# A change to a kernel

A Trainium2 kernel in raw Bass. Each change is traced through the code before it is run; then its result is given, and at the end why.

## The inputs

From the reference program:

~~~python
D_MODEL = 1024
BATCH = 1
SEQ = 512
DEPTH = 2
DEC_BATCH = 8
DEC_SEQ = 8
PAST_LEN = 1024
PAGE_SIZE = 128
N_META = 16
N_BRANCH = 4
BRANCH_W = 256
D_FF = 2816
CONV_C = 256
CONV_K = 31
RET_HEADS = 4
RET_DK = 64
RET_DV = 64
GLA_HEADS = 4
GLA_DK = 32
GLA_DV = 64
GLA_RANK = 16
GLA_TAU = 16.0
DIFF_HEADS = 4
DIFF_HD = 32
DIFF_VD = 2 * DIFF_HD
REL_BUCKETS = 32
REL_MAX_DIST = 128
CHUNK = 128
Q_BLOCK = 128
ROPE_BASE = 10000.0
EPS = 1e-6
IN_SIZES = (CONV_C, CONV_C,
            RET_HEADS * RET_DK, RET_HEADS * RET_DK, RET_HEADS * RET_DV, RET_HEADS * RET_DV,
            GLA_HEADS * GLA_DK, GLA_HEADS * GLA_DK, GLA_HEADS * GLA_DV, GLA_HEADS * GLA_DV, GLA_RANK,
            DIFF_HEADS * 2 * DIFF_HD, DIFF_HEADS * 2 * DIFF_HD, DIFF_HEADS * DIFF_VD,
            N_BRANCH * D_MODEL)
N_IN = sum(IN_SIZES)
kernel_name = "hybrid_gated_branch_decoder_step"
~~~

The reference program's inputs, by name, type and shape:

~~~text
x_prompt: float32 [1, 512, 1024]
x_sample: float32 [8, 8, 1024]
cache_k: float32 [2, 80, 128, 4, 64]
cache_v: float32 [2, 80, 128, 4, 64]
page_table: int32 [8, 8]
state_ret: float32 [2, 8, 4, 64, 64]
state_gla: float32 [2, 8, 4, 32, 64]
state_conv: float32 [2, 8, 30, 256]
meta_tokens: float32 [16, 1024]
rel_bias: float32 [32, 4]
norm_ffn1: float32 [2, 1024]
ffn1_gate: float32 [2, 1024, 2816]
ffn1_up: float32 [2, 1024, 2816]
ffn1_down: float32 [2, 2816, 1024]
norm_mix: float32 [2, 1024]
w_in: float32 [2, 1024, 7184]
b_in: float32 [2, 7184]
conv_w: float32 [2, 31, 256]
conv_b: float32 [2, 256]
conv_ln_g: float32 [2, 256]
conv_ln_b: float32 [2, 256]
ret_gn: float32 [2, 4, 64]
gla_alpha_w: float32 [2, 16, 128]
gla_alpha_b: float32 [2, 128]
gla_gn: float32 [2, 4, 64]
q_norm: float32 [2, 32]
k_norm: float32 [2, 32]
lam_q1: float32 [2, 32]
lam_k1: float32 [2, 32]
lam_q2: float32 [2, 32]
lam_k2: float32 [2, 32]
diff_subln: float32 [2, 64]
w_branch: float32 [2, 4, 256, 1024]
w_out: float32 [2, 1024, 1024]
norm_ffn2: float32 [2, 1024]
ffn2_gate: float32 [2, 1024, 2816]
ffn2_up: float32 [2, 1024, 2816]
ffn2_down: float32 [2, 2816, 1024]
~~~

## The kernel

This version passes the check below. Parts that the changes do not touch are left out, as marked.

~~~python
from contextlib import ExitStack
import math
import numpy as np
import concourse.bass as bass
from concourse import mybir
F32 = mybir.dt.float32
F32R = mybir.dt.float32r
U32 = mybir.dt.uint32
I32 = mybir.dt.int32
ALU = mybir.AluOpType
ACT = mybir.ActivationFunctionType
AX_X = mybir.AxisListType.X
ds = bass.ds
P = 128
D, FF, DEPTH = 1024, 2816, 2
KD, KF = D // P, FF // P
NB, NT = 8, 8
META, SEQ = 16, 512
TS = NB * NT
T = TS + META + SEQ
HALF = T // 2
LP = META + SEQ
PAST, PAGE = 1024, 128
PAGES = PAST // PAGE
POOL = NB * PAGES * 5 // 4
H = 4
CK = 31
EPS = 1e-6
ATT_SCALE = 32 ** -0.5
NEG = -1e30
RING = 4
WINDOWS = 5
U_FFN1, U_DOWN1 = 0, 2 * KF
U_MIX = U_DOWN1 + 24
U_GATES = U_MIX + 24
U_OUT = U_GATES + 40
U_FFN2 = U_OUT + 8
U_DOWN2 = U_FFN2 + 2 * KF
UNITS = U_DOWN2 + 24
QUADS = UNITS // RING
DOWN_BLOCKS = (8, 8, KF - 16)
V_COLS = (1024, 1792, 2832)
Z_COLS = (2320, 2448, 2576, 2704, 512, 640, 768, 896, 1536, 1664, 1280, 1408, 2048, 2176,
# ... lines 44 to 49 stand in the diff
P_GB = P_ZB + NZ + 1
P_CW = P_GB + 32
P_CB, P_LG, P_LB = P_CW + 2 * CK, P_CW + 2 * CK + 2, P_CW + 2 * CK + 4
# ... lines 53 to 57 left out
NP_ = P_AW + P
CONSTS = 6
REL = PAST + NT
# ... lines 61 to 72 left out
def split_cols(ap):
    return ap.rearrange("p (h t) -> p h t", h=2)
def build(nc, h_in, wstream, wlow, params, vbias, cache_k, cache_v, page_table, st_ret, st_gla,
# ... lines 76 to 80 left out
    with ExitStack() as ctx:
# ... lines 82 to 92 left out
        x_hi = keep("x_hi", [P, KD, T], F32R)
        x_lo = keep("x_lo", [P, KD, T], F32R)
# ... lines 95 to 106 left out
        prm = keep("prm", [P, NP_ - P])
        ones = keep("ones", [P, 3, P])
        ident = keep("ident", [P, P])
        coef = keep("coef", [P, 8])
# ... lines 111 to 114 left out
        TB = 4 * T
        Z = place("Z", [P, NZ, T], F32, arena)
        V = place("V", [P, WINDOWS, 768], F32, arena + NZ * TB)
        od = place("od", [P, 2, T], F32, arena + NZ * TB + 15360)
        work = arena + NZ * TB + 15360 + 2 * TB
        GL = V[96:112, 0, 0:T]
        def area(name, shape, offset, dt=F32):
            size = 4 * int(np.prod(shape[1:]))
            assert offset % 32 == 0 and work + offset + size <= arena_end, (name, offset, size)
            return place(name, shape, dt, work + offset)
        kpage = area("kpage", [P, 2, PAGES, 2 * P], 0)
        vpage = area("vpage", [P, 2, PAGES, 256], 16384)
        low_raw = area("low_raw", [P, 8, P], 32768)
        low_hi = area("low_hi", [P, 8, P], 36864, F32R)
        low_lo = area("low_lo", [P, 8, P], 40960, F32R)
        vb = area("vb", [P, 768], 45056)
        s_bias = area("s_bias", [P, PAST + NT], 32768)
# ... lines 132 to 139 stand in the diff
        p_bias = area("p_bias", [P, H, LP], 0)
        p_prob = area("p_prob", [P, 2, 2, LP], 8448)
# ... lines 142 to 149 left out
        seqs = area("seqs", [P, NB], 33920)
        ss = area("ss", [P, 2, NB, P], 33984)
# ... lines 152 to 163 left out
        g_vm = area("g_vm", [P, NB, 256], 22272)
# ... lines 165 to 168 left out
        g_ss = area("g_ss", [P, NB, 256], 39552)
        aw = area("aw", [P, P], 47744)
        g_seqs = area("g_seqs", [P, NB], 48256)
        g_ql = Z[:, 0:2, :]
        g_kl = Z[:, 2:4, :]
        g_b = Z[:, RK, :]
# ... lines 175 to 181 stand in the diff
        branch_tiles = [Z[:, CG, :], Z[:, CG + 1, :], Z[:, RQ, :], Z[:, RQ + 1, :],
                        Z[:, GQ, :], Z[:, GQ + 1, :], od[:, 0, :], od[:, 1, :]]
# ... lines 184 to 192 left out
        assert (2 * KD + 6) * TB <= NZ * TB + 15360
        ps = ctx.enter_context(nc.psum_tensor("ps", [P, 8, 512], F32))
        def pair(p):
            return ps[:, 2 * p:2 * p + 2, 0:HALF]
# ... lines 197 to 204 left out
        units_multiplied = sem("units_multiplied")
# ... lines 206 to 226 left out
        def msem(name):
            cleared.append(sem(name))
            return cleared[-1]
        v_products, v_ready, z_ready = msem("v_products"), msem("v_ready"), msem("z_ready")
        low_loaded, low_high, low_split, low_product = (msem(n) for n in ("low_loaded", "low_high", "low_split", "low_product"))
        vector_chain, scalar_chain = msem("vector_chain"), msem("scalar_chain")
        vb_loaded, attn_tables_loaded, lam_ready = msem("vb_loaded"), msem("attn_tables_loaded"), msem("lam_ready")
        lam_products, lam_sums, lam_exps = msem("lam_products"), msem("lam_sums"), msem("lam_exps")
        keys_loaded = [msem(f"keys_loaded_{i}") for i in range(2)]
        values_loaded = [msem(f"values_loaded_{i}") for i in range(2)]
        qk_squared, qk_summed, qk_root, qk_normed = (msem(n) for n in ("qk_squared", "qk_summed", "qk_root", "qk_normed"))
        queries_placed = msem("queries_placed")
        sample_scores, sample_max, sample_exp, sample_scaled, sample_turned, sample_pt, sample_pv, sample_copied, sample_placed = (
            msem("sample_" + n) for n in ("scores", "max", "exp", "scaled", "turned", "pt", "pv", "copied", "placed"))
        prompt_bias_loaded = msem("prompt_bias_loaded")
        prompt_scores, prompt_max, prompt_exp, prompt_attn, prompt_turned, prompt_pt, prompt_pv, prompt_evac = (
            msem("prompt_" + n) for n in ("scores", "max", "exp", "attn", "turned", "pt", "pv", "evac"))
        ret_tables_loaded = msem("ret_tables_loaded")
        rope_swapped, rope_turned, ret_scaled, ret_blocks, ret_keys, ret_scores, ret_decayed, ret_mixed, ret_evac, ret_update, ret_state = (
            msem(n) for n in ("rope_swapped", "rope_turned", "ret_scaled", "ret_blocks", "ret_keys", "ret_scores",
                              "ret_decayed", "ret_mixed", "ret_evac", "ret_update", "ret_state"))
        ret_spread, ret_s_update, ret_s_state = msem("ret_spread"), msem("ret_s_update"), msem("ret_s_state")
        gla_tables_loaded = msem("gla_tables_loaded")
        alpha_product, alpha_log, gla_summed, gla_exp_b, gla_diff, gla_exp_last, gla_scaled, gla_blocks, gla_keys = (
            msem(n) for n in ("alpha_product", "alpha_log", "gla_summed", "gla_exp_b", "gla_diff", "gla_exp_last",
                              "gla_scaled", "gla_blocks", "gla_keys"))
        lvl_diff, lvl_exp, lvl_ready, lvl_scores, lvl_taken = (msem("level_" + n) for n in ("diff", "exp", "ready", "scores", "taken"))
        gla_mixed, gla_evac, gla_update, gla_state, gla_spread, gla_s_update, gla_s_state = (
            msem("gla_" + n) for n in ("mixed", "evac", "update", "state", "spread", "s_update", "s_state"))
# ... lines 256 to 261 stand in the diff
        mixers_stored = msem("mixers_stored")
        gate_tanh, branch_products, branch_taken, merged_steps, merged_high, merged_ready = (
            msem(n) for n in ("gate_tanh", "branch_products", "branch_taken", "merged_steps", "merged_high", "merged_ready"))
        nums = [s.num for s in cleared]
# ... lines 266 to 271 stand in the diff
        MIXER_STORES = 10
        POOL_LOADS = ((vb_loaded, 1), (low_loaded, 1), (attn_tables_loaded, 9), (prompt_bias_loaded, 1),
                      (ret_tables_loaded, 8), (gla_tables_loaded, 6), (conv_loaded, 2))
        block = ctx.enter_context(nc.Block())
        @block.sync
        def _(sp):
            def load_unit(quad, slot):
                sp.wait_ge(weights_low, 4 * quad + slot + 1)
                sp.dma_start(w_raw[:, slot, :, :], wstream[ds(4 * quad + slot, 1)].rearrange("a p (k m) -> (a p) k m", k=8)
                             ).then_inc(weights_loaded[slot], 16)
            def load_quads(l, first, count):
                with sp.Fori(0, count) as i:
                    for s in range(RING):
                        load_unit(l * QUADS + first + i, s)
            def load_pages(l, b, cache, room, loaded):
                for pg in range(PAGES):
                    page = sp.value_load(pages[0:1, b * PAGES + pg:b * PAGES + pg + 1], min_val=0, max_val=POOL - 1)
                    sp.dma_start(room[:, b % 2, pg, :], cache[ds(l * POOL + page, 1)].rearrange("a p n -> (a p) n")).then_inc(loaded[b % 2], 16)
# ... lines 290 to 293 left out
            with sp.Fori(0, DEPTH) as l:
                load_quads(l, 1, U_MIX // RING)
                sp.wait_ge(mixers_open, l + 1)
# ... lines 297 to 315 stand in the diff
            sp.wait_ge(residual_added, 4 + 24 * DEPTH)
            sp.dma_start(y_out, hT[:, :, :]).then_inc(y_stored, 16)
            sp.wait_ge(y_stored, 16)
            for s in range(RING):
                sp.wait_ge(weights_loaded[s], 16 * (DEPTH * QUADS + 1))
        @block.gpsimd
        def _(pl):
            pl.dma_start(prm[:, :], params[0][:, 0:NP_ - P]).then_inc(params_loaded, 16)
            pl.dma_start(pages[:, :], page_table).then_inc(consts_loaded, 16)
            pl.dma_start(ones[:, :, :], c_ones).then_inc(consts_loaded, 16)
            pl.dma_start(ident[:, :], c_ident).then_inc(consts_loaded, 16)
            pl.dma_start(coef[:, 0:2], c_coef).then_inc(consts_loaded, 16)
# ... lines 328 to 337 left out
            with pl.Fori(0, DEPTH) as l:
# ... lines 339 to 342 left out
                pl.dma_start(vb[:, :], vbias[ds(l, 1)].to_broadcast([P, 768])).then_inc(vb_loaded, 16)
                pl.dma_start(low_raw[:, :, :], wlow[ds(l, 1)].rearrange("a p (k m) -> (a p) k m", k=8)).then_inc(low_loaded, 16)
# ... lines 345 to 351 stand in the diff
                                  ap=[[RL, 16], [1, PAST + NT]])
                    pl.dma_start(s_bias[t:P - NT + t + 1:NT, :], src).then_inc(attn_tables_loaded, 16)
                pl.dma_start(new_mask[:, :, :], c_newmask).then_inc(attn_tables_loaded, 16)
                pl.wait_ge(qk_normed, 4)
                pl.dma_start(k_out[ds(l, 1)].rearrange("a p j t -> (a p) j t"), Z[:, DK:DK + 2, :]).then_inc(mixers_stored, 16)
                pl.dma_start(v_out[ds(l, 1), 0:80, 0:1].rearrange("a p w n -> (a p) (w n)"), V[0:80, 0, 512:768]).then_inc(mixers_stored, 16)
                pl.dma_start(v_out[ds(l, 1), :, 1:WINDOWS].rearrange("a p w n -> (a p) w n"), V[:, 1:WINDOWS, 512:768]).then_inc(mixers_stored, 16)
                pl.wait_ge(conv_rows, 4)
                pl.wait_ge(conv_gated, 3)
                pl.dma_start(conv_out[ds(l, 1)].rearrange("a p j r -> (a p) j r"), ue_p[:, :, LP:LP + CK - 1]).then_inc(mixers_stored, 16)
                for j in range(2):
                    pl.dma_start(convs_out[ds(l, 1), :, j:j + 1].rearrange("a p j b r -> (a p) (j b) r"),
                                 ue_s[:, j, :, NT:NT + CK - 1]).then_inc(mixers_stored, 16)
# ... lines 365 to 404 left out
        def _(act):
            def split_high(quad, slot):
                act.wait_ge(weights_loaded[slot], 16 * quad + 16)
                act.wait_ge(units_multiplied, 4 * quad + slot + 1)
                act.activation(w_hi[:, slot, :, :], w_raw[:, slot, :, :], ACT.Copy).then_inc(weights_high, 1)
            def unit_done(quad, slot):
                act.wait_ge(units_multiplied, 4 * quad + slot + 1 + RING)
            def inverse_root(room, sums, width, done):
                link(act.activation(split_cols(room), sums, ACT.Ln, bias=EPS, scale=1.0 / width))
                act.activation(room, room, ACT.Exp, scale=-0.5).then_inc(done, 1)
# ... lines 415 to 441 left out
            def residual(l, r0, first, units, gain):
                with act.Fori(0, 2) as i:
                    for j in range(4):
                        r = l * 24 + r0 + i * 4 + j
                        for u in range(units):
                            pos = j * units + u
                            quad = l * QUADS + first // RING + i * units + pos // RING
                            if u == units - 1:
                                act.wait_ge(residual_added, r + 1 + 4)
                                act.wait_ge(squares_summed, r + 7)
                            split_high(quad + 1, pos % RING)
                        m = i * 4 + j
                        square_and_split(hT[:, ds(m, 1), :], tmp[:, j % 2:j % 2 + 1, :],
                                         None if gain is None else prm[:, ds(m + gain, 1)], x_hi[:, ds(m, 1), :])
            chain = [0]
            def link(ins):
# ... lines 458 to 507 stand in the diff
                def exps(x):
                    n = META if x < H else P
                    ns = META + P * (x // H)
                    act.wait_ge(prompt_max, x + 1)
# ... lines 512 to 517 stand in the diff
                    if x + 1 < len(steps):
                        exps(x + 1)
# ... lines 520 to 523 left out
                    if j:
                        link(act.activation(p_turn[:, x % 2, 0:j * P], ps[:, 4 + x % 2, 0:j * P], ACT.Copy))
                    act.activation(p_meta[64:64 + META, x % 2, 0:n], ps[0:META, 6, 0:n], ACT.Copy).then_inc(prompt_pt, 1)
                    if h % 2:
                        c0, n = (TS, META) if j == 0 else window(j)
                        act.wait_ge(prompt_pv, x + 1)
                        act.activation(od[:, h // 2, c0:c0 + n], ps[:, 7, 0:n], ACT.Copy).then_inc(prompt_evac, 1)
# ... lines 531 to 604 left out
            def gates(l):
                with act.Fori(0, 2) as i:
                    for mm in range(4):
                        m = i * 4 + mm
                        for n in range(5):
                            pos = mm * 5 + n
                            quad, slot = l * QUADS + U_GATES // RING + i * 5 + pos // RING, pos % RING
# ... lines 612 to 622 left out
            for m in range(KD):
# ... lines 624 to 627 left out
                square_and_split(hT[:, m, :], tmp[:, m % 2, :], prm[:, P_GAIN + m:P_GAIN + m + 1], x_hi[:, m, :])
                if m % 2:
                    act.wait_ge(weights_loaded[m // 2], 16)
                    act.activation(w_hi[:, m // 2, :, :], w_raw[:, m // 2, :, :], ACT.Copy).then_inc(weights_high, 1)
            act.wait_ge(bias_row_stored, 16)
            with act.Fori(0, DEPTH) as l:
                norm(l, 0)
                gate_up(l, 0, U_FFN1)
# ... lines 636 to 642 stand in the diff
                head_norms()
                branches()
# ... lines 645 to 652 left out
        def _(pe):
            def products(p, slot, blocks, k0, xh, xl, start=True, stop=True, wh=None, wl=None):
                wh = w_hi[:, slot, :, :] if wh is None else wh
                wl = w_lo[:, slot, :, :] if wl is None else wl
                for k in range(blocks[0], blocks[1]):
                    for n, (wp, xp) in enumerate(((wh, xh), (wl, xh), (wh, xl))):
                        for half in range(2):
                            mm = pe.matmul(ps[:, 2 * p + half, 0:HALF], wp[:, k, :],
                                           xp[:, k0 + k - blocks[0], half * HALF:(half + 1) * HALF],
                                           start=start and k == blocks[0] and n == 0,
                                           stop=stop and k == blocks[1] - 1 and n == 2)
                return mm
            def unit_ready(quad, slot):
                pe.wait_ge(weights_low, 4 * quad + slot + 1 + RING)
            def sum_tile(p, mat, tile, start=True, stop=True):
                for half in range(2):
                    mm = pe.matmul(ps[:, 2 * p + half, 0:HALF], mat, tile[:, half * HALF:(half + 1) * HALF], start=start, stop=stop)
                return mm
# ... lines 671 to 674 left out
            def gate_up(l, f, first):
                pe.wait_ge(x_ready, l * 24 + 8 * (2 * f + 1))
                pe.sem_inc(phases_entered, 1)
                with pe.Fori(0, KF // 2) as i:
                    for j in range(2):
                        quad = l * QUADS + first // RING + i
                        pe.wait_ge(hidden_made, l * 2 * KF + f * KF + i * 2 + j + 1)
                        for part in range(2):
                            unit_ready(quad, 2 * j + part)
                            if j + part == 2:
                                pe.wait_ge(log_ready, l * 3 + 2 * f + 1)
                            products(2 * j + part, 2 * j + part, (0, 8), 0, x_hi, x_lo).then_inc(units_multiplied, 1)
            def residual(l, r0, first, blocks, xh, xl):
                units = len(blocks)
                with pe.Fori(0, 2) as i:
                    for j in range(4):
                        pe.wait_ge(residual_added, l * 24 + r0 + i * 4 + j + 1)
                        for u in range(units):
                            pos = j * units + u
# ... lines 694 to 699 stand in the diff
                pe.wait_ge(x_ready, l * 24 + 16)
                for g in range(3):
                    s0 = 2 * g % RING
                    for w in range(WINDOWS):
                        c0, n = window(w)
                        idx = WINDOWS * g + w
                        if w == 0:
                            unit_ready(l * QUADS + U_MIX // RING + 2 * g // RING, s0 + 1)
                        if idx >= 8:
                            pe.wait_ge(v_ready, idx - 7)
                        for k in range(KD):
                            for m, (xp, wp) in enumerate(((x_hi, w_hi), (x_hi, w_lo), (x_lo, w_hi))):
                                mm = pe.matmul(ps[0:n, idx % 8, 0:256], xp[:, k, c0:c0 + n], wp[:, s0:s0 + 2, k, :],
# ... lines 713 to 736 stand in the diff
                        pe.wait_ge(sample_max, p)
                    for b2 in range(2):
                        pe.wait_ge(keys_loaded[b2], 16 * PAGES * (p + 1))
                        for j in range(2):
                            r0 = 64 * b2 + 32 * j
                            q = qbd[:, j, 2 * p + b2, :]
                            for half in range(2):
# ... lines 744 to 764 stand in the diff
                    j, h = steps[x]
                    c0, n = (TS, META) if j == 0 else window(j)
# ... lines 767 to 769 left out
                    for i in range(2):
                        r0 = 32 * (2 * (h % 2) + i)
                        q = Z[r0:r0 + 32, DQ + h // 2, c0:c0 + n]
                        k = Z[r0:r0 + 32, DK + h // 2, TS:TS + ns]
                        mm = pe.matmul(ps[0:n, 2 * i, 0:min(ns, 512)], q, k[:, 0:min(ns, 512)], start=True, stop=True)
# ... lines 775 to 780 stand in the diff
                for x, (j, h) in enumerate(steps):
                    n = META if j == 0 else P
# ... lines 783 to 793 left out
                    r0 = 64 * (h % 2)
# ... lines 795 to 929 left out
            def gates(l):
                pe.wait_ge(hn_log_ready, 7)
                pe.sem_inc(phases_entered, 1)
                with pe.Fori(0, 2) as i:
                    for mm_ in range(4):
                        m = i * 4 + mm_
                        for n in range(5):
                            pos = mm_ * 5 + n
                            quad, slot = l * QUADS + U_GATES // RING + i * 5 + pos // RING, pos % RING
# ... lines 939 to 942 left out
                            else:
                                pe.wait_ge(br_split, 8)
                                for b in range(4):
                                    pe.wait_ge(gate_tanh, m * 4 + b + 1)
                                    last = products(b, slot, (2 * b, 2 * b + 2), 2 * b, br_hi, br_lo)
                                    last.then_inc(*((branch_products, 1) if b < 3 else (units_multiplied, 1)))
                pe.wait_ge(merged_ready, KD)
                pe.drain().then_inc(mixers_left, 1)
            pe.sem_inc(units_multiplied, RING)
# ... lines 952 to 957 left out
            with pe.Fori(0, DEPTH) as l:
                norm(l, 0)
                gate_up(l, 0, U_FFN1)
                pe.wait_ge(hidden_ready, l * 2 * KF + KF)
                pe.sem_inc(phases_entered, 1)
# ... lines 963 to 969 stand in the diff
                head_norms()
                gates(l)
# ... lines 972 to 978 left out
        def _(v):
            def split_low(quad, slot):
                v.wait_ge(weights_high, 4 * quad + slot + 1)
                v.tensor_tensor(w_lo[:, slot, :, :], w_raw[:, slot, :, :], w_hi[:, slot, :, :].bitcast(F32), ALU.subtract).then_inc(weights_low, 1)
            def unit_done(quad, slot):
                v.wait_ge(units_multiplied, 4 * quad + slot + 1 + RING)
# ... lines 985 to 1029 left out
            def residual(l, r0, first, units, scale, gain):
                with v.Fori(0, 2) as i:
                    for j in range(4):
                        r = l * 24 + r0 + i * 4 + j
                        m = i * 4 + j
                        for u in range(units):
                            pos = j * units + u
                            quad, slot = l * QUADS + first // RING + i * units + pos // RING, pos % RING
# ... lines 1038 to 1054 left out
            def project(l):
# ... lines 1056 to 1058 left out
                for g in range(3):
                    for w in range(WINDOWS):
                        n = window(w)[1]
                        idx = WINDOWS * g + w
                        quad = l * QUADS + U_MIX // RING + 2 * g // RING
                        if w < WINDOWS - 1:
                            v.wait_ge(v_products, 4 * g + w + 1)
                        else:
                            unit_done(quad, 2 * g % RING + 1)
                        v.tensor_tensor(V[0:n, w, 256 * g:256 * g + 256], ps[0:n, idx % 8, 0:256], vb[0:n, 256 * g:256 * g + 256], ALU.add).then_inc(v_ready, 1)
                    for s in range(2):
# ... lines 1070 to 1085 stand in the diff
                v.scalar_tensor_tensor(coef[:, 5:6], coef[:, 1:2], coef[:, 4:5], coef[:, 0:1], ALU.mult, ALU.add)
                link(v.memset(qbd[:, :, :, :], 0.0))
                v.wait_ge(qk_normed, 4)
                for j in range(2):
                    for g in range(4):
# ... lines 1091 to 1102 stand in the diff
                        v.wait_ge(sample_turned, p)
                    link(v.tensor_tensor_reduce(out=s_prob[:, 0:PAST], in0=ps[:, 0:2, :].rearrange("p b c -> p (b c)"), in1=s_bias[:, 0:PAST],
                                                scale=ATT_SCALE, scalar=-3e38, op0=ALU.add, op1=ALU.max, accum_out=coef[:, 7:8]))
                    link(v.tensor_tensor_reduce(out=s_prob[:, PAST:PAST + TS], in0=ps[:, 2, 0:TS], in1=new_bias[:, p, :],
                                                scale=ATT_SCALE, scalar=coef[:, 7:8], op0=ALU.add, op1=ALU.max, accum_out=coef[:, 6:7]))
                    v.tensor_scalar(coef[:, 6:7], coef[:, 6:7], -1.0, None, ALU.mult).then_inc(sample_max, 1)
                    v.wait_ge(sample_exp, p + 1)
# ... lines 1110 to 1116 stand in the diff
                        for j in range(2):
# ... lines 1118 to 1123 stand in the diff
            def conv_inputs():
                for j in range(2):
                    v.wait_ge(conv_tanh, j + 1)
                    v.scalar_tensor_tensor(glu[:, j, :], Z[:, CG + j, :], 1.0, Z[:, CA + j, :], ALU.add, ALU.mult).then_inc(conv_gated, 1)
                v.wait_ge(conv_gated, 2)
                v.memset(ue_p[:, :, 0:CK - 1], 0.0).then_inc(conv_gated, 1)
            def conv_taps(first, end):
                if first == 0:
                    v.wait_ge(conv_rows, 4)
                    v.wait_ge(conv_gated, 3)
                for n in range(first, end):
                    k, j, part = taps[n]
                    tap = prm[:, P_CW + CK * j + k:P_CW + CK * j + k + 1]
                    if part:
                        src = ue_p[:, j, k:k + LP]
                        dst = Z[:, CG + j, TS:T]
                    else:
                        src = ue_s[:, j, :, k:k + NT]
                        dst = Z[:, CG + j, 0:TS].rearrange("p (b t) -> p b t", b=NB)
                    if k == 0:
                        v.tensor_scalar(dst, src, tap, prm[:, P_CB + j:P_CB + j + 1], ALU.mult, ALU.add).then_inc(conv_steps, 1)
                    else:
                        v.wait_ge(conv_steps, n - 3)
                        v.scalar_tensor_tensor(dst, src, tap, dst, ALU.mult, ALU.add).then_inc(conv_steps, 1)
            def attention_prompt():
                steps = [(j, h) for j in range(WINDOWS) for h in range(H)]
                def biased(x):
# ... lines 1151 to 1157 left out
                    for i in range(2):
                        src = ps[0:n, 2 * i:2 * i + 2, :].rearrange("p b c -> p (b c)")[:, 0:ns]
                        ins = v.tensor_tensor_reduce(out=p_prob[0:n, x % 2, i, 0:ns], in0=src, in1=p_bias[0:n, h, LP - P - t0:LP - P - t0 + ns],
# ... lines 1161 to 1166 stand in the diff
                for x, (j, h) in enumerate(steps):
                    n = META if j == 0 else P
# ... lines 1169 to 1174 left out
                    link(v.tensor_tensor(sums[:, 1:2], sums[:, 1:2], coef[0:n, 4:5], ALU.mult))
# ... lines 1176 to 1180 left out
            def retention():
# ... lines 1182 to 1184 left out
                for t in range(4):
                    a, b = rtmp[:, t % 2, 0, :], rtmp[:, t % 2, 1, :]
                    scale = 1.0 if t < 2 else 64 ** -0.5
# ... lines 1188 to 1409 left out
            with v.Fori(0, DEPTH) as l:
                gate_up(l, 0, U_FFN1)
# ... lines 1412 to 1418 stand in the diff
                head_norms()
                branches()
# ... lines 1421 to 1424 left out
def constants():
    f = np.float32
    col = np.arange(T)
    pos = np.where(col < TS, PAST + col % NT, col - TS).astype(np.int32)
# ... lines 1429 to 1471 left out
    ones = np.stack([(b[:, None] == b[None, :]) for b in block_of], axis=1).astype(f)
# ... lines 1473 to 1475 left out
    part = row // 8 % 2
    coef = np.stack([part == 0, part == 1], axis=1).astype(f)
# ... lines 1478 to 1480 left out
def tiles_of(w, c0=0, n=None):
    n = w.shape[1] if n is None else n
    w = w[:, c0:c0 + n]
    return w.reshape(w.shape[0] // P, P, n // P, P).transpose(2, 1, 0, 3)
# ... lines 1485 to 1492 left out
def layouts(a):
# ... lines 1494 to 1497 left out
    units = []
    low = np.zeros((DEPTH, P, 8, P), f)
    prm = np.zeros((DEPTH + 1, P, NP_), f)
    vb = np.zeros((DEPTH, 768), f)
    for l in range(DEPTH):
        w_in = a["w_in"][l]
        for f_ in (1, 2):
            pair_ = np.stack([tiles_of(a[f"ffn{f_}_gate"][l]), tiles_of(a[f"ffn{f_}_up"][l])], axis=1)
            ffn = [pair_.reshape(2 * KF, P, 8, P), down_units(a[f"ffn{f_}_down"][l])]
# ... lines 1507 to 1513 stand in the diff
                units.append(tiles_of(a["w_out"][l]))
            else:
                units += ffn
        low[l, :, :, 0:16] = w_in[:, LOW_COL:LOW_COL + 16].reshape(8, P, 16).transpose(1, 0, 2)
        b = a["b_in"][l]
        vb[l] = np.concatenate([b[c:c + 256] for c in V_COLS])
        p = prm[l]
        for i, name in enumerate(("norm_ffn1", "norm_mix", "norm_ffn2")):
            p[:, P_GAIN + 8 * i:P_GAIN + 8 * i + 8] = per_tile(a[name][l])
        for i, c in enumerate(Z_COLS):
            p[:, P_ZB + i] = b[c:c + P]
# ... lines 1525 to 1590 left out
~~~

## The check

Each version is built for the chip and then run in the instruction-level simulator with its race detector on. The run must end, and the outputs must be finite and agree with the reference within bounds. A version can fail by a data race, a semaphore race, a deadlock, NaN or inf, wrong values, a read of memory that it has not written, or a refusal by the build. The simulator fills memory that was never written with NaN and refuses most reads of bytes that still belong to an earlier tile. The race detector takes semaphore waits and drains, with what follows from them, as order. Queue order serves between TensorE's matmuls and transposes, except in the row-tile case below; on another engine it does not order a compute instruction's write after an earlier compute instruction's read, whatever the distance. It also counts as data races, when nothing orders them, two engines on one PSUM bank and 32-partition quadrant, reads included; two matmuls from different row tiles of one tiling mode into one bank and quadrant; and two Pool instructions in which different Q7 cores both read or both write the same 16 partitions, the cores being counted from each operand's start partition. A wait on an engine's compute instruction covers its earlier compute instructions. Most reads of SBUF or PSUM bytes last written under another tensor's name are refused, padding included.

## Change 1, to the kernel above

~~~diff
--- before.py
+++ after.py
@@ -44,6 +44,8 @@
           256, 384, 0, 128)
 DQ, DK, RQ, RK, GQ, GK, RG, GR, CG, CA = 0, 2, 4, 6, 8, 9, 10, 12, 14, 16
 NZ = len(Z_COLS)
+Z_ORDER = (DQ, DQ + 1, DK, DK + 1, CG, CG + 1, CA, CA + 1, RQ, RQ + 1, RK, RK + 1, GQ, GK, RG, RG + 1, GR, GR + 1)
+Z_FIRST, Z_BEFORE = 4, 6
 LOW_COL, GATE_COL = 2304, 3088
 P_GAIN = 0
 P_ZB = P_GAIN + 24
@@ -132,8 +134,7 @@
         new_bias = area("new_bias", [P, 4, TS], 36896)
         new_mask = area("new_mask", [P, 4, TS], 37920)
         qbd = area("qbd", [P, 2, NB, 32], 38944)
-        n_sq = area("n_sq", [P, 2, T], 40992)
-        n_root = area("n_root", [P, 2, T], 45728)
+        n_room = area("n_room", [P, 4, T], 40992)
         s_prob = area("s_prob", [P, PAST + TS], 40992)
         s_turn = area("s_turn", [P, 9, P], 45344)
         s_out = area("s_out", [P, P], 49952)
@@ -175,7 +176,7 @@
         g_eb = Z[:, RK + 1, :]
         ue_s = place("ue_s", [P, 2, NB, CK - 1 + NT], F32, sum_room)
         ue_p = Z[:, CA:CA + 2, 0:CK - 1 + LP]
-        glu = area("glu", [P, 2, T], 40992)
+        glu = Z[:, GR:GR + 2, :]
         hn_root = area("hn_root", [P, 4, T], 0)
         hn_sq = area("hn_sq", [P, 4, T], 12032)
         TG = 0
@@ -256,6 +257,7 @@
         conv_loaded, conv_tanh, conv_gated, conv_rows, conv_done = (msem("conv_" + n) for n in ("loaded", "tanh", "gated", "rows", "done"))
         hn_summed, hn_centered, hn_squared, hn_totalled, hn_root_ready, hn_normed = (
             msem("head_norm_" + n) for n in ("mean", "centered", "squared", "totalled", "root", "normed"))
+        qk_log = msem("qk_log")
         conv_steps, silu_ready = msem("conv_steps"), msem("silu_ready")
         hn_log_ready = msem("head_norm_log")
         act_tanh, br_ready, br_high, br_split = msem("branch_tanh"), msem("branch_ready"), msem("branch_high"), msem("branch_split")
@@ -266,6 +268,7 @@
         assert nums == list(range(nums[0], nums[0] + len(nums)))
         od_tiles, gla_tiles, ret_tiles, conv_tiles = ([(branch_tiles[n + i], c + i) for i in range(2)]
                                                       for n, c in ((6, 0), (4, P_GGN), (2, P_RGN), (0, P_LG)))
+        QK_BANKS = (1, 2, 0, 1)
         HEAD_NORMS = ((3, 64, od_tiles[0:1]), (0, 64, od_tiles[1:2]), (1, 64, gla_tiles[0:1]), (2, 64, gla_tiles[1:2]),
                       (3, 64, ret_tiles[0:1]), (0, 64, ret_tiles[1:2]), (1, 256, conv_tiles))
         FINISHED = (6, 7, 4, 5, 2, 3, 0, 1)
@@ -297,19 +300,29 @@
                 sp.sem_inc(phases_entered, 1)
                 sp.wait_ge(x_ready, l * 24 + 16)
                 sp.sem_inc(phases_entered, 1)
-                first_pages = [(b, *what) for what in ((cache_k, kpage, keys_loaded), (cache_v, vpage, values_loaded)) for b in range(2)]
-                for i in range((U_GATES - U_MIX) // RING):
-                    for s in range(RING):
+                def load_mix(i, slots=range(RING)):
+                    for s in slots:
                         load_unit(l * QUADS + 1 + U_MIX // RING + i, s)
-                    if i < len(first_pages):
-                        load_pages(l, *first_pages[i])
+                def load_pair(p, cache, room, loaded):
+                    for b in (2 * p, 2 * p + 1):
+                        load_pages(l, b, cache, room, loaded)
+                load_mix(0)
+                load_pages(l, 0, cache_k, kpage, keys_loaded)
+                load_mix(1)
+                load_pages(l, 1, cache_k, kpage, keys_loaded)
+                load_mix(2)
+                load_pages(l, 0, cache_v, vpage, values_loaded)
+                load_mix(3)
+                load_pages(l, 1, cache_v, vpage, values_loaded)
                 for p in range(1, 4):
                     sp.wait_ge(sample_scores, p)
-                    for b in (2 * p, 2 * p + 1):
-                        load_pages(l, b, cache_k, kpage, keys_loaded)
+                    load_pair(p, cache_k, kpage, keys_loaded)
+                    if p < 3:
+                        load_mix(3 + p, (0, 1))
                     sp.wait_ge(sample_pv, p)
-                    for b in (2 * p, 2 * p + 1):
-                        load_pages(l, b, cache_v, vpage, values_loaded)
+                    load_pair(p, cache_v, vpage, values_loaded)
+                    if p < 3:
+                        load_mix(3 + p, (2, 3))
                 sp.wait_ge(sample_pv, 4)
                 sp.sem_inc(mixers_left, 1)
                 load_quads(l, 1 + U_GATES // RING, (UNITS - U_GATES) // RING)
@@ -345,7 +358,7 @@
                 for j in range(2):
                     pl.dma_start(ue_s[:, j, :, 0:CK - 1],
                                  st_conv[ds(l, 1), :, j:j + 1].rearrange("a p j b r -> (a p) (j b) r")).then_inc(conv_loaded, 16)
-                pl.wait_ge(z_ready, NZ + 1)
+                pl.wait_ge(z_ready, Z_FIRST + 1)
                 pl.wait_ge(v_ready, 15)
                 for t in range(NT):
                     src = bass.AP(tensor=scratch.tensor, offset=scratch.offset + NT - 1 - t,
@@ -458,50 +471,59 @@
                 chain[0] += 1
                 ins.then_inc(scalar_chain, 1)
                 act.wait_ge(scalar_chain, chain[0])
+            def tile(l, c):
+                pos = c + 6
+                quad, slot = l * QUADS + U_MIX // RING + pos // RING, pos % RING
+                if c >= 0:
+                    z = Z_ORDER[c]
+                    unit_done(quad, slot)
+                    act.activation(split_cols(Z[:, z, :]), pair(min(c, 3)), ACT.Identity, bias=prm[:, P_ZB + z:P_ZB + z + 1]).then_inc(z_ready, 1)
+                split_high(quad + 1, slot)
             def project(l):
                 act.wait_ge(mixers_open, l + 1)
                 act.sem_inc(phases_entered, 1)
                 act.wait_ge(low_loaded, 16)
                 act.activation(low_hi[:, :, :], low_raw[:, :, :], ACT.Copy).then_inc(low_high, 1)
-                for c in range(-6, NZ):
-                    pos = c + 6
-                    quad, slot = l * QUADS + U_MIX // RING + pos // RING, pos % RING
-                    if c >= 0:
-                        unit_done(quad, slot)
-                        act.activation(split_cols(Z[:, c, :]), pair(c % 4), ACT.Identity, bias=prm[:, P_ZB + c:P_ZB + c + 1]).then_inc(z_ready, 1)
-                    split_high(quad + 1, slot)
+                for c in range(-6, Z_FIRST):
+                    tile(l, c)
                 act.wait_ge(low_product, 1)
-                act.activation(split_cols(GL), ps[0:16, 4:6, 0:HALF], ACT.Identity, bias=prm[0:16, P_ZB + NZ:P_ZB + NZ + 1]).then_inc(z_ready, 1)
-            def attention_sample():
-                for t in range(4 + 1):
-                    if t < 4:
-                        act.wait_ge(z_ready, NZ + 1)
-                        if t >= 2:
-                            act.wait_ge(qk_summed, t - 1)
-                        act.activation(n_sq[:, t % 2, :], Z[:, t, :], ACT.Square).then_inc(qk_squared, 1)
-                    if t >= 1:
-                        act.wait_ge(qk_summed, t)
-                        if t >= 3:
-                            act.wait_ge(qk_normed, t - 2)
-                        inverse_root(n_root[:, (t - 1) % 2, :], pair((t - 1) % 2), 32, qk_root)
+                act.activation(split_cols(GL), ps[0:16, 0:2, 0:HALF], ACT.Identity, bias=prm[0:16, P_ZB + NZ:P_ZB + NZ + 1]).then_inc(z_ready, 1)
+            def attention_sample(l):
+                act.wait_ge(v_ready, 15)
+                act.wait_ge(z_ready, Z_FIRST + 1)
+                for t in range(4):
+                    act.activation(n_room[:, t, :], Z[:, t, :], ACT.Square).then_inc(qk_squared, 1)
+                for t in range(4):
+                    act.wait_ge(qk_summed, t + 1)
+                    act.activation(split_cols(n_room[:, t, :]), pair(QK_BANKS[t]), ACT.Ln, bias=EPS, scale=1.0 / 32).then_inc(qk_log, 1)
+                for t in range(4):
+                    act.wait_ge(qk_log, t + 1)
+                    act.activation(n_room[:, t, :], n_room[:, t, :], ACT.Exp, scale=-0.5).then_inc(qk_root, 1)
                 act.wait_ge(lam_sums, 1)
-                act.activation(coef[:, 2:4], ps[:, 7, 0:2], ACT.Exp).then_inc(lam_exps, 1)
-                for j in range(2):
-                    act.activation(Z[:, CG + j, :], Z[:, CG + j, :], ACT.Tanh, scale=0.5).then_inc(conv_tanh, 1)
-                for j in range(2):
-                    act.wait_ge(conv_loaded, 32)
-                    act.wait_ge(conv_gated, j + 1)
-                    act.activation(ue_s[:, j, :, CK - 1:CK - 1 + NT], glu[:, j, 0:TS].rearrange("p (b t) -> p b t", b=NB),
-                                   ACT.Copy, scale=0.5).then_inc(conv_rows, 1)
-                    act.activation(ue_p[:, j, CK - 1:CK - 1 + LP], glu[:, j, TS:T], ACT.Copy, scale=0.5).then_inc(conv_rows, 1)
+                act.activation(coef[:, 2:4], ps[:, 4, 0:2], ACT.Exp).then_inc(lam_exps, 1)
+                for c in range(Z_FIRST, Z_BEFORE):
+                    tile(l, c)
                 for p in range(4):
                     act.wait_ge(sample_max, p + 1)
                     act.activation(s_prob[:, :], s_prob[:, :], ACT.Exp, bias=coef[:, 6:7], accum_out=coef[:, 7:8]).then_inc(sample_exp, 1)
+                    tile(l, Z_BEFORE + 3 * p)
                     act.wait_ge(sample_turned, p + 1)
                     act.activation(s_turn[:, 0:8, :], ps[:, 3:5, :].rearrange("p b (s r) -> p (b s) r", s=4), ACT.Copy).then_inc(sample_pt, 1)
                     act.activation(s_turn[0:TS, 8, :], ps[0:TS, 5, 0:P], ACT.Copy).then_inc(sample_pt, 1)
+                    tile(l, Z_BEFORE + 3 * p + 1)
                     act.wait_ge(sample_pv, p + 1)
-                    act.activation(s_out[:, :], ps[:, 6, 0:P], ACT.Copy).then_inc(sample_copied, 1)
+                    act.activation(s_out[:, :], ps[:, 5, 0:P], ACT.Copy).then_inc(sample_copied, 1)
+                    tile(l, Z_BEFORE + 3 * p + 2)
+                    if p == 0:
+                        act.wait_ge(z_ready, 9)
+                        for j in range(2):
+                            act.activation(Z[:, CG + j, :], Z[:, CG + j, :], ACT.Tanh, scale=0.5).then_inc(conv_tanh, 1)
+                        for j in range(2):
+                            act.wait_ge(conv_loaded, 32)
+                            act.wait_ge(conv_gated, j + 1)
+                            act.activation(ue_s[:, j, :, CK - 1:CK - 1 + NT], glu[:, j, 0:TS].rearrange("p (b t) -> p b t", b=NB),
+                                           ACT.Copy, scale=0.5).then_inc(conv_rows, 1)
+                            act.activation(ue_p[:, j, CK - 1:CK - 1 + LP], glu[:, j, TS:T], ACT.Copy, scale=0.5).then_inc(conv_rows, 1)
             def prompt_steps():
                 return [(j, h) for j in range(WINDOWS) for h in range(H)]
             def attention_prompt():
@@ -512,6 +534,7 @@
                     for i in range(2):
                         act.activation(p_prob[0:n, x % 2, i, 0:ns], p_prob[0:n, x % 2, i, 0:ns], ACT.Exp,
                                        bias=small[0:n, x % 2, i:i + 1], accum_out=small[0:n, x % 2, 2 + i:3 + i]).then_inc(prompt_exp, 1)
+                act.wait_ge(z_ready, NZ + 1)
                 steps = prompt_steps()
                 exps(0)
                 for x, (j, h) in enumerate(steps):
@@ -636,7 +659,7 @@
                 residual(l, 0, U_DOWN1, 3, None)
                 norm(l, 1)
                 project(l)
-                attention_sample()
+                attention_sample(l)
                 attention_prompt()
                 retention()
                 gla()
@@ -694,6 +717,12 @@
                             unit_ready(l * QUADS + first // RING + i * units + pos // RING, pos % RING)
                             products(j, pos % RING, (0, blocks[u]), 8 * u, xh, xl, start=u == 0,
                                      stop=u == units - 1).then_inc(units_multiplied, 1)
+            def tile(l, c):
+                pos = c + 6
+                unit_ready(l * QUADS + U_MIX // RING + pos // RING, pos % RING)
+                if c >= Z_FIRST:
+                    pe.wait_ge(z_ready, c + 1)
+                products(min(c, 3), pos % RING, (0, 8), 0, x_hi, x_lo).then_inc(units_multiplied, 1)
             def project(l):
                 pe.wait_ge(mixers_open, l + 1)
                 pe.sem_inc(phases_entered, 1)
@@ -713,24 +742,22 @@
                                                start=k == 0 and m == 0, stop=k == KD - 1 and m == 2)
                         mm.then_inc(*((v_products, 1) if w < WINDOWS - 1 else (units_multiplied, 2)))
                 pe.wait_ge(v_ready, 15)
-                for c in range(NZ):
-                    pos = c + 6
-                    unit_ready(l * QUADS + U_MIX // RING + pos // RING, pos % RING)
-                    if c >= 4:
-                        pe.wait_ge(z_ready, c - 3)
-                    products(c % 4, pos % RING, (0, 8), 0, x_hi, x_lo).then_inc(units_multiplied, 1)
+                for c in range(Z_FIRST):
+                    tile(l, c)
                 pe.wait_ge(low_split, 1)
-                pe.wait_ge(z_ready, NZ - 3)
-                products(NZ % 4, 0, (0, 8), 0, x_hi, x_lo, wh=low_hi, wl=low_lo).then_inc(low_product, 1)
-            def attention_sample():
-                pe.wait_ge(z_ready, NZ + 1)
+                pe.wait_ge(z_ready, 1)
+                products(0, 0, (0, 8), 0, x_hi, x_lo, wh=low_hi, wl=low_lo).then_inc(low_product, 1)
+            def attention_sample(l):
+                pe.wait_ge(z_ready, Z_FIRST + 1)
                 for t in range(4):
                     pe.wait_ge(qk_squared, t + 1)
-                    if t >= 2:
-                        pe.wait_ge(qk_root, t - 1)
-                    sum_tile(t % 2, ones[:, 2, :], n_sq[:, t % 2, :]).then_inc(qk_summed, 1)
+                    if t == 3:
+                        pe.wait_ge(qk_log, 1)
+                    sum_tile(QK_BANKS[t], ones[:, 2, :], n_room[:, t, :]).then_inc(qk_summed, 1)
                 pe.wait_ge(lam_products, 1)
-                pe.matmul(ps[:, 7, 0:2], ones[0:32, 0, :], coef[0:32, 2:4], start=True, stop=True).then_inc(lam_sums, 1)
+                pe.matmul(ps[:, 4, 0:2], ones[0:32, 0, :], coef[0:32, 2:4], start=True, stop=True).then_inc(lam_sums, 1)
+                for c in range(Z_FIRST, Z_BEFORE):
+                    tile(l, c)
                 pe.wait_ge(queries_placed, 1)
                 for p in range(4):
                     if p:
@@ -744,21 +771,26 @@
                                 pe.matmul(ps[r0:r0 + 32, half, :], q, kpage[:, b2, 4 * half:4 * half + 4, P * j:P * j + P], start=True, stop=True)
                             mm = pe.matmul(ps[r0:r0 + 32, 2, 0:TS], q, Z[:, DK + j, 0:TS], start=True, stop=True)
                     mm.then_inc(sample_scores, 1)
+                    tile(l, Z_BEFORE + 3 * p)
                     pe.wait_ge(sample_scaled, p + 1)
+                    if p:
+                        pe.wait_ge(sample_copied, p)
                     for s in range(8):
                         pe.transpose(ps[:, 3 + s // 4, s % 4 * P:(s % 4 + 1) * P], s_prob[:, s * P:(s + 1) * P], ident[:, :])
                     pe.transpose(ps[0:TS, 5, 0:P], s_prob[:, PAST:PAST + TS], ident[:, :]).then_inc(sample_turned, 1)
+                    tile(l, Z_BEFORE + 3 * p + 1)
                     pe.wait_ge(sample_pt, 2 * (p + 1))
                     for b2 in range(2):
                         pe.wait_ge(values_loaded[b2], 16 * PAGES * (p + 1))
                         for j in range(2):
                             r0 = 64 * b2 + 32 * j
                             for s in range(PAGES):
-                                pe.matmul(ps[:, 6, r0:r0 + 32], vpage[:, b2, s, P * j:P * j + P], s_turn[:, s, r0:r0 + 32],
+                                pe.matmul(ps[:, 5, r0:r0 + 32], vpage[:, b2, s, P * j:P * j + P], s_turn[:, s, r0:r0 + 32],
                                           start=s == 0, stop=False)
-                            mm = pe.matmul(ps[:, 6, r0:r0 + 32], V[0:TS, 0, 512 + P * j:512 + P * j + P], s_turn[0:TS, 8, r0:r0 + 32],
+                            mm = pe.matmul(ps[:, 5, r0:r0 + 32], V[0:TS, 0, 512 + P * j:512 + P * j + P], s_turn[0:TS, 8, r0:r0 + 32],
                                            start=False, stop=True)
                     mm.then_inc(sample_pv, 1)
+                    tile(l, Z_BEFORE + 3 * p + 2)
             def attention_prompt():
                 steps = [(j, h) for j in range(WINDOWS) for h in range(H)]
                 def scores(x):
@@ -775,6 +807,7 @@
                         if ns > 512:
                             mm = pe.matmul(ps[0:n, 2 * i + 1, 0:ns - 512], q, k[:, 512:ns], start=True, stop=True)
                     mm.then_inc(prompt_scores, 1)
+                pe.wait_ge(z_ready, NZ + 1)
                 pe.wait_ge(sample_pt, 8)
                 pe.wait_ge(sample_copied, 4)
                 scores(0)
@@ -963,7 +996,7 @@
                 residual(l, 0, U_DOWN1, DOWN_BLOCKS, hid_hi, hid_lo)
                 norm(l, 1)
                 project(l)
-                attention_sample()
+                attention_sample(l)
                 attention_prompt()
                 retention()
                 gla()
@@ -1070,16 +1103,18 @@
                         split_low(quad + 1, 2 * g % RING + s)
                 v.wait_ge(low_high, 1)
                 v.tensor_tensor(low_lo[:, :, :], low_raw[:, :, :], low_hi[:, :, :].bitcast(F32), ALU.subtract).then_inc(low_split, 1)
-                for c in range(NZ):
-                    pos = c + 6
-                    split_low(l * QUADS + U_MIX // RING + pos // RING + 1, pos % RING)
-            def attention_sample():
+                for c in range(Z_FIRST):
+                    tile(l, c)
+            def tile(l, c):
+                pos = c + 6
+                split_low(l * QUADS + U_MIX // RING + pos // RING + 1, pos % RING)
+            def attention_sample(l):
                 v.tensor_tensor(coef[0:32, 2:4], prm[0:32, P_LAM:P_LAM + 2], prm[0:32, P_LAM + 2:P_LAM + 4], ALU.mult).then_inc(lam_products, 1)
                 v.tensor_scalar(hb[:, :], prm[:, P_GB:P_GB + 32], 0.5, None, ALU.mult)
                 for t in range(4):
                     v.wait_ge(qk_root, t + 1)
                     c = P_QN if t < 2 else P_KN
-                    v.scalar_tensor_tensor(Z[:, t, :], Z[:, t, :], prm[:, c:c + 1], n_root[:, t % 2, :], ALU.mult, ALU.mult).then_inc(qk_normed, 1)
+                    v.scalar_tensor_tensor(Z[:, t, :], Z[:, t, :], prm[:, c:c + 1], n_room[:, t, :], ALU.mult, ALU.mult).then_inc(qk_normed, 1)
                 v.wait_ge(lam_exps, 1)
                 link(v.tensor_tensor(coef[:, 4:5], coef[:, 3:4], coef[:, 2:3], ALU.subtract))
                 link(v.tensor_tensor(coef[:, 4:5], coef[:, 4:5], prm[:, P_LI:P_LI + 1], ALU.subtract))
@@ -1091,12 +1126,12 @@
                         ins = v.tensor_copy(qbd[32 * g:32 * g + 32, j, :, 8 * g:8 * g + 8],
                                             Z[32 * g:32 * g + 32, DQ + j, 0:TS].rearrange("p (b t) -> p b t", b=NB))
                 ins.then_inc(queries_placed, 1)
-                conv_inputs()
+                for c in range(Z_FIRST, Z_BEFORE):
+                    tile(l, c)
                 v.wait_ge(attn_tables_loaded, 16 * 9)
                 link(v.tensor_tensor(new_bias[:, :, :].rearrange("p a (b s) -> p a b s", s=NT),
                                      new_mask[:, :, :].rearrange("p a (b s) -> p a b s", s=NT),
                                      s_bias[:, None, None, PAST:PAST + NT].to_broadcast([P, 4, NB, NT]), ALU.add))
-                v.wait_ge(conv_rows, 4)
                 for p in range(4):
                     v.wait_ge(sample_scores, p + 1)
                     if p:
@@ -1110,7 +1145,14 @@
                     link(v.reciprocal(coef[:, 7:8], coef[:, 7:8]))
                     link(v.tensor_tensor(coef[:, 7:8], coef[:, 7:8], coef[:, 5:6], ALU.mult))
                     v.tensor_scalar(s_prob[:, :], s_prob[:, :], coef[:, 7:8], None, ALU.mult).then_inc(sample_scaled, 1)
-                    conv_taps(len(taps) * p // 4, len(taps) * (p + 1) // 4)
+                    part = len(taps) // 9
+                    n = 3 * part * (p - 1)
+                    if p:
+                        conv_taps(n, n + part)
+                    tile(l, Z_BEFORE + 3 * p)
+                    if p:
+                        conv_taps(n + part, n + 2 * part)
+                    tile(l, Z_BEFORE + 3 * p + 1)
                     v.wait_ge(sample_copied, p + 1)
                     for h2 in range(2):
                         rows = s_out[64 * h2:64 * h2 + 64, :].rearrange("p (b j r) -> p b j r", b=2, j=2)
@@ -1118,6 +1160,11 @@
                             ins = v.tensor_tensor(od[64 * h2:64 * h2 + 64, j, 2 * NT * p:2 * NT * (p + 1)].rearrange("p (b t) -> p b t", b=2),
                                                   rows[:, :, j, 16 * h2:16 * h2 + 8], rows[:, :, j, 16 * h2 + 8:16 * h2 + 16], ALU.add)
                     ins.then_inc(sample_placed, 1)
+                    if p:
+                        conv_taps(n + 2 * part, n + 3 * part if p < 3 else len(taps))
+                    tile(l, Z_BEFORE + 3 * p + 2)
+                    if p == 0:
+                        conv_inputs()
                 v.wait_ge(conv_steps, len(taps))
                 v.sem_inc(conv_done, 1)
             taps = [(k, j, part) for k in range(CK) for j in range(2) for part in range(2)]
@@ -1161,6 +1208,7 @@
                                                      scale=ATT_SCALE, scalar=-3e38, op0=ALU.add, op1=ALU.max, accum_out=small[0:n, x % 2, 4 + i:5 + i])
                     link(ins)
                     v.tensor_scalar(small[0:n, x % 2, 0:2], small[0:n, x % 2, 4:6], -1.0, None, ALU.mult).then_inc(prompt_max, 1)
+                v.wait_ge(z_ready, NZ + 1)
                 v.wait_ge(prompt_bias_loaded, 16)
                 v.wait_ge(sample_turned, 4)
                 biased(0)
@@ -1412,7 +1460,7 @@
                 residual(l, 0, U_DOWN1, 3, 0.25, None)
                 norm(l)
                 project(l)
-                attention_sample()
+                attention_sample(l)
                 attention_prompt()
                 retention()
                 gla()
@@ -1507,7 +1555,7 @@
             if f_ == 1:
                 units += ffn
                 units += [tiles_of(w_in, c, 256) for c in V_COLS]
-                units += [tiles_of(w_in, c, P) for c in Z_COLS]
+                units += [tiles_of(w_in, Z_COLS[z], P) for z in Z_ORDER]
                 branch = a["w_branch"][l].reshape(8, P, KD, P).transpose(2, 1, 0, 3)
                 gate = tiles_of(w_in, GATE_COL, 4 * D).reshape(4, KD, P, 8, P)
                 units.append(np.concatenate([gate, branch[None]], axis=0).transpose(1, 0, 2, 3, 4).reshape(40, P, 8, P))
~~~

### Trace

1. Hunks in order.
- `Z_ORDER`, `Z_FIRST=4`, `Z_BEFORE=6`: new tile order.
- `n_sq`/`n_root` become `n_room` [P,4,T] at offset 40992.
- `glu` moves to `Z[:, GR:GR+2, :]`.
- New semaphore `qk_log`; `QK_BANKS=(1,2,0,1)`.
- SP: mix weight loads interleaved with page loads.
- Pool: `z_ready` wait drops to 5.
- ACT: `tile(l, c)`, GL from banks 0,1, batched Square/Ln/Exp, lambda from bank 4, twelve tiles inside the sample loop, conv work moved to p=0.
- PE: `tile`, GL into pair 0, sums by `QK_BANKS`, lambda into bank 4, `sample_pv` results in bank 5.
- DVE: tiles and conv taps spread over the sample loop.
- Prompt attention: `z_ready` 19 waits on three engines.
- Host: units packed by `Z_ORDER`.

2. Does the tile count hold? Tiles 0 to 3 raise `z_ready` to 4 and GL makes it 5. For c=4, PE waits `z_ready` c+1 = 5. After tile 4 the count is 6, which is what tile 5 waits for. Tile 17 waits for 18 and leaves 19 = `NZ + 1`. From c=3 on, all use `pair(3)`, banks 6 and 7, and each wait includes the previous evacuation. GL writes pair 0 after `pe.wait_ge(z_ready, 1)`, so tile 0 has left it. This closes.

3. `n_room`: 4 × 592 × 4 = 9472 bytes, 40992 to 50464, the same end as the old `n_root`. It lies over `low_lo` and `vb`. ACT has passed `low_product` and waits `v_ready` 15, so PE and DVE have finished with both. The Ln on slot t waits `qk_summed` t+1, after PE has read the square; Exp waits `qk_log` t+1. DVE writes `s_prob` over it only after `v.wait_ge(qk_normed, 4)`. The bytes are ordered.

4. Banks of the norm sums. `pair(p)` is `ps[:, 2*p:2*p+2, 0:HALF]`, HALF=296.
- t=0: pair 1, banks 2 and 3.
- t=1: pair 2, banks 4 and 5.
- t=2: pair 0, banks 0 and 1.
- t=3: pair 1 again, after `pe.wait_ge(qk_log, 1)`.
The first use of each pair follows `z_ready` 5, so tiles 1, 2 and GL are evacuated. The reuse at t=3 is covered for t=0's Ln.

5. Lambda. Next on PE comes `pe.wait_ge(lam_products, 1)`, then `pe.matmul(ps[:, 4, 0:2], ones[0:32, 0, :], coef[0:32, 2:4], ...)`. Bank 4 columns 0:2 are in pair 2, where t=1's sum lies. ACT reads it in `act.activation(split_cols(n_room[:, t, :]), pair(QK_BANKS[t]), ACT.Ln, ...)` at t=1, which increments `qk_log` to 2. Does PE know that read is done?
- The strongest `qk_log` wait before the lambda matmul is 1, the Ln of t=0.
- `qk_squared` 4 comes from the Squares, which stand before every Ln on ACT.
- `lam_products` comes from DVE's first instruction in `attention_sample`, which waits for no Ln.
- No `qk_root` or `qk_normed` wait lies between.
So nothing orders the matmul after the t=1 Ln. In the old code lambda used bank 7, and its sums used pairs 0 and 1 only, so this overlap is new.

6. Could queue order serve? The accesses are on PE and ACT, two engines. The Trainium skill states that a TensorE write and a ScalarE read of one bank and quadrant at once raise `PSUM_COLLISION`, with different columns no excuse. Here even the bytes coincide: columns 0:2 of bank 4, on all 128 partitions. On a schedule where the matmul comes first, two columns of the q norm would also be replaced. The missing order exists on every schedule and in both layers.

7. Bank 4 afterwards: ACT's `lam_exps` read waits `lam_sums`. The p=0 transposes into bank 4 wait `sample_scaled`, and DVE reached that after `lam_exps`. Bank 5: transposes at p≥1 wait `sample_copied` p; the value matmuls wait `sample_pt` 2(p+1), after both copies. Scores at p=0 follow `queries_placed`, which follows `qk_normed` 4 and hence all Ln reads. These are ordered.

8. Weights and deadlock. Tile c splits the unit of `load_mix((c+6)//4)`.
- c=6 (p=0): pos 12, load 3 slot 0. Load 3 waits for the splits of pos 8 to 11, tiles 2 to 5, all before the loop.
- c=10 (p=1): pos 16, load 4 slot 0, after `sample_scores` 1, waiting on tile 6's split; no circle.
- `load_mix(4, (2, 3))` needs pos 15, tile 9 at p=1; keys for p=1 were already issued.
- `load_mix(5, (0, 1))` needs tiles 10 and 11; tile 11 follows p=1's values, already issued.
- `load_mix(5, (2, 3))` needs tiles 12 and 13, with keys and values of p=2 issued.
- c=17: pos 23, load 5 slot 3, available.
No cycle appears.

9. Conv. CG and CA are order positions 4 to 7, so `z_ready` 9 covers them before Tanh. `glu` occupies Z tiles 12 and 13, projected last as c=16 and 17. ACT's rewrite of them at p=3 follows `sample_max` 3, which DVE signals after `conv_rows` 4 at p=1's first taps. So ACT's own earlier reads are finished and DVE's writes precede. Taps: 124//9 = 13; p=1 takes 0 to 39, p=2 39 to 78, p=3 78 to 124. All are covered once.

10. Pool's bias loads wait `z_ready` 5 and `v_ready` 15. They fall on `low_raw` and `low_hi`, whose last PE use precedes GL's evacuation. Host packing matches: position c carries `Z_COLS[Z_ORDER[c]]`, and ACT writes `Z[:, z, :]` with bias `P_ZB + z`.

11. The one fault found is step 5: the lambda matmul writes bank 4 with no wait on ACT's t=1 Ln read of it. It is met in the first layer, before the sample loop, and does not depend on timing for a detector that goes by waits. The remaining accesses are ordered. The forecast is a data race over PSUM bank 4.

Verdict before the run: it fails with a data race (chance of passing: 4 in 100).

### Result

The version failed with a data race.

~~~text
PsumBankConflict: PSUM bank conflict (core 0): PE WRITE(ps) and the earlier Activation READ(ps) both use PSUM bank 4, partitions 0-31, and nothing orders them: the earlier instruction is Activation instruction #174 and engine PE is only synchronized with Activation instructions through #173.
Prior Instruction I-3119 : ACT Activation wait:S[qk_summed]>=2 out=[dt.float32@n_room_80_set+592:[[2368, 128], [1, 592]]] in=[dt.float32@ps_set+2048:[[4096, 128], [512, 2], [1, 296]], 0.000001, 0.03125, 0] func=ActivationFunctionType.Ln  update:S[qk_log]++1
Current Instruction I-6018 :  PE Matmult wait:S[lam_products]>=1 out=[dt.float32@ps_set+2048:[[4096, 128], [1, 2]]] in=[dt.float32@coef_63_set+2:[[8, 32], [1, 2]], dt.float32@ones_61_set:[[384, 32], [1, 128]]] start_tensor_calc=True stop_tensor_calc=True tile_size=(32, 128) tile_position=(0, 0)  update:S[lam_sums]++1
~~~

## Trying a fix

Step 5 found this. Activation instruction #174 is the t=1 Ln, whose update is `qk_log`; PE knows Activation only through #173, the t=0 Ln. The PE WRITE at `ps_set+2048` is the lambda matmul. It needs `qk_log` 2; a wait there keeps bank 4.

~~~diff
--- before.py
+++ after.py
@@ -756,4 +756,5 @@
                     sum_tile(QK_BANKS[t], ones[:, 2, :], n_room[:, t, :]).then_inc(qk_summed, 1)
                 pe.wait_ge(lam_products, 1)
+                pe.wait_ge(qk_log, 2)
                 pe.matmul(ps[:, 4, 0:2], ones[0:32, 0, :], coef[0:32, 2:4], start=True, stop=True).then_inc(lam_sums, 1)
                 for c in range(Z_FIRST, Z_BEFORE):
~~~

The wait puts the lambda matmul after the t=1 Ln read of banks 4 and 5. It cannot block: that Ln needs only `qk_summed` 2, which PE has already issued, and `qk_log` reaches 4. The other pair reuse, t=3, already waits for the t=0 Ln. Later users of banks 4 to 7 appear ordered. The remaining risk is a second fault in the sample loop or in left-out lines that the first one hid. Chance of passing: 88 in 100.

The patched version passed the check.

The patched version passed, so no second fault was hidden behind the first in this check; it was not run on a chip. The patch cures the fault: `qk_log` 2 is the smallest count that includes the t=1 Ln. It also holds the next tile, which uses banks 6 and 7 and stands behind the lambda matmul on PE. Every other part of the change is kept.

## Why change 1 failed

The rule is in the message and in the Trainium skill's page on PSUM: a TensorE write and a ScalarE read of one bank and quadrant at once raise `PSUM_COLLISION`, and the read mostly gets wrong data. A chip would go wrong whenever the two overlap, and also if the matmul wrote its two columns before the Ln read them (not run). Before the change no wait was needed here, because lambda had bank 7 to itself while the norm sums kept to banks 0 to 3.

The trace in hindsight. The forecast was right, by the true cause. Step 5 decided it. The result settles that `lam_products` and `qk_squared` carry no order past the t=0 Ln.

One slip: step 10, "`low_raw` and `low_hi`, whose last PE use". PE never reads `low_raw`; its printed readers are ACT and DVE, DVE's ending before `low_split`, which PE awaits ahead of the product. The conclusion stands.

The patched version's pass bears out steps 2, 7, 8 and 9 in the simulator.

To carry over. When a change moves a small matmul or its neighbours to other PSUM banks, list every read and write of the new bank and quadrants by other engines and find what orders each before or after the matmul. For an earlier access that is a wait, direct or through another engine, on that access or on a later compute instruction or drain of its engine; a wait for an earlier instruction of that engine does not cover it.
